# A change to a kernel

A Trainium2 kernel in raw Bass. Each change is traced through the code before it is run; then its result is given, and at the end why.

## The inputs

From the reference program:

~~~python
D_MODEL = 1024
BATCH = 1
SEQ = 512
DEPTH = 2
DEC_BATCH = 8
DEC_SEQ = 8
PAST_LEN = 4096
PAGE_SIZE = 128
N_MIXERS = 2
N_HEADS = 4
DK = D_MODEL // 8
DV = D_MODEL // 4
QK_W = N_HEADS * DK
V_W = N_HEADS * DV
CONV_W = 4
GATE_RANK = 16
GLA_NORMALIZER = 16.0
D_FF = ((8 * D_MODEL // 3 + 255) // 256) * 256
MLSTM_CHUNK = 64
GLA_CHUNK = 32
N_MLSTM = (DEPTH + 1) // 2
N_GLA = DEPTH // 2
EPS = 1e-6
kernel_name = 'hybrid_mlstm_gla_macaron_step'
_drawn_inputs = setup_inputs
def setup_inputs(seed: int = 0) -> dict:
    key = jax.random.key(seed)
    ks = jax.random.split(key, 24)
    nrm = lambda k, shape, s: jax.random.normal(k, shape, jnp.float32) * s
    mlstm_in_w = 2 * QK_W + 2 * V_W + 2 * N_HEADS
    gla_in_w = 2 * QK_W + 2 * V_W + GATE_RANK
    f_bias = jnp.linspace(3.0, 6.0, N_HEADS, dtype=jnp.float32)[None, :] + nrm(ks[15], (N_MLSTM, N_HEADS), 0.01)
    return {
        'x_prompt': nrm(ks[0], (BATCH, SEQ, D_MODEL), 1.0),
        'x_sample': nrm(ks[1], (DEC_BATCH, DEC_SEQ, D_MODEL), 1.0),
        'state_mlstm_C': nrm(ks[2], (N_MLSTM, DEC_BATCH, N_HEADS, DK, DV), 0.5),
        'state_mlstm_n': nrm(ks[3], (N_MLSTM, DEC_BATCH, N_HEADS, DK), 0.5),
        'state_mlstm_m': nrm(ks[4], (N_MLSTM, DEC_BATCH, N_HEADS), 0.5),
        'state_mlstm_conv': nrm(ks[5], (N_MLSTM, DEC_BATCH, CONV_W - 1, 2 * QK_W), 1.0),
        'state_gla_S': nrm(ks[6], (N_GLA, DEC_BATCH, N_HEADS, DK, DV), 0.5),
        'norm_w': 1.0 + nrm(ks[7], (DEPTH, 3, D_MODEL), 0.02),
        'final_norm_w': 1.0 + nrm(ks[8], (D_MODEL,), 0.02),
        'ffn_w_gate': nrm(ks[9], (DEPTH, 2, D_MODEL, D_FF), D_MODEL ** -0.5),
        'ffn_w_up': nrm(ks[10], (DEPTH, 2, D_MODEL, D_FF), D_MODEL ** -0.5),
        'ffn_w_down': nrm(ks[11], (DEPTH, 2, D_FF, D_MODEL), D_FF ** -0.5),
        'mlstm_w_in': nrm(ks[12], (N_MLSTM, D_MODEL, mlstm_in_w), D_MODEL ** -0.5),
        'mlstm_conv_w': nrm(ks[13], (N_MLSTM, CONV_W, 2 * QK_W), CONV_W ** -0.5),
        'mlstm_conv_b': nrm(ks[14], (N_MLSTM, 2 * QK_W), 0.01),
        'mlstm_b_i': nrm(ks[16], (N_MLSTM, N_HEADS), 0.1),
        'mlstm_b_f': f_bias,
        'mlstm_hnorm_w': 1.0 + nrm(ks[17], (N_MLSTM, V_W), 0.02),
        'mlstm_w_out': nrm(ks[18], (N_MLSTM, V_W, D_MODEL), V_W ** -0.5),
        'gla_w_in': nrm(ks[19], (N_GLA, D_MODEL, gla_in_w), D_MODEL ** -0.5),
        'gla_w_a2': nrm(ks[20], (N_GLA, GATE_RANK, QK_W), GATE_RANK ** -0.5),
        'gla_b_a': nrm(ks[21], (N_GLA, QK_W), 0.01),
        'gla_hnorm_w': 1.0 + nrm(ks[22], (N_GLA, V_W), 0.02),
        'gla_w_out': nrm(ks[23], (N_GLA, V_W, D_MODEL), V_W ** -0.5),
    }
def setup_inputs(seed=0):
    import zlib
    import numpy as np
    out = dict(_drawn_inputs(seed))
    spreads = {}
    factors = {'final_norm_w': 2.995, 'mlstm_hnorm_w': 3.27, 'gla_b_a': 8.0, 'gla_hnorm_w': 6.328}
    for name, (base, spread) in spreads.items():
        noise = np.random.default_rng([zlib.crc32(name.encode()), seed]).standard_normal(out[name].shape)
        drawn = base * np.exp(spread * noise) if base else spread * noise
        out[name] = __import__('jax').numpy.asarray(drawn.astype(out[name].dtype))
    for name, factor in factors.items():
        out[name] = (out[name] * factor).astype(out[name].dtype)
    return out
~~~

## The kernel

This version passes the check below. Parts that the changes do not touch are left out, as marked.

~~~python
import concourse.bass as bass
from concourse import mybir
from contextlib import ExitStack
import numpy as np
D_MODEL = 1024
SEQ, DEC_BATCH, DEC_SEQ = 512, 8, 8
N_HEADS, DK, DV = 4, 128, 256
CONV_W = 4
GATE_RANK = 16
GLA_NORMALIZER = 16.0
D_FF = 2816
EPS = 1e-6
P = 128
SAMPLE = DEC_BATCH * DEC_SEQ
TOK = SAMPLE + SEQ
HALF_TOK = TOK // 2
KT_X = D_MODEL // P
GROUPS = ((0, 8), (8, 8), (16, 6))
N_CH = SEQ // P
TT = 1 + N_CH
# ... lines 21 to 25 left out
NEG = -1e30
QK_SCALE = DK ** -0.5
# ... lines 28 to 34 stand in the diff
        for part in ("a", "mixer", "b"):
            norm = 3 * layer + ("a", "mixer", "b").index(part)
            if part == "mixer":
                for kind, pairs in (("QK", 4), ("MIX", 8), ("OUT", 4)):
                    out.append(dict(kind=kind, pairs=pairs, base=pair, mixer=layer, norm=norm, k=KT_X))
                    pair += pairs
# ... lines 41 to 51 stand in the diff
                out.append(dict(kind="D", pairs=4, base=pair, ffn=ffn, norm=norm, k=k, k0=k0,
                                group=g, hidden=hidden, last=g == len(GROUPS) - 1))
                pair += 4
    return out, pair
PHASES, N_PAIRS = schedule()
def constants():
    s, t = np.arange(P)[:, None], np.arange(P)[None, :]
    ident = np.eye(P, dtype=np.float32)
    ones = np.ones((P, P), np.float32)
# ... lines 61 to 73 left out
C_ID, C_ONE, C_CAUSAL, C_CAUSAL_S = 0, P, 2 * P, 3 * P
# ... lines 75 to 88 left out
UNIT = KT_X // 2 * P
# ... lines 90 to 97 left out
def program(nc, io):
# ... lines 99 to 101 left out
    with ctx:
        def sb(name, shape, dt=f32):
            return ctx.enter_context(nc.sbuf_tensor(name, shape, dt))
        def sem(name):
            return ctx.enter_context(nc.semaphore(name))
# ... lines 107 to 109 left out
        raw = sb("raw", [P, 2, RAW_ALL])
# ... lines 111 to 114 left out
        qt, kt = sb("qt", [P, N_HEADS, TOK]), sb("kt", [P, N_HEADS, TOK])
        og = sb("og", [P, KT_X, TOK])
        th_hi = inner.enter_context(nc.sbuf_tensor("th_hi", [P, 4, 4, HALF_TOK], f32r))
        inner.close()
# ... lines 119 to 125 stand in the diff
        level_mask = sb("level_mask", [P, len(LEVELS) + 1, P], mybir.dt.uint8)
        conv_w = inner.enter_context(nc.sbuf_tensor("conv_w", [P, KT_X, CONV_W + 1], f32))
# ... lines 128 to 156 left out
        ps = ctx.enter_context(nc.psum_tensor("ps", [P, 8, 512], f32))
# ... lines 158 to 163 left out
        ident, ones = cst[:, C_ID:C_ID + P], cst[:, C_ONE:C_ONE + P]
# ... lines 165 to 170 left out
        def T(i):
            return scratch[:, i, :]
        def T2(i):
            return scratch[:, i:i + 2, :]
        def cut2(ap):
            return ap.rearrange("p (c n) -> p c n", c=2)
# ... lines 177 to 202 left out
        def half_of(ap, c):
            return ap[..., c * HALF_TOK:(c + 1) * HALF_TOK]
# ... lines 205 to 209 left out
        def raw_w(half):
            return raw[:, half, 0:2 * UNIT]
        W12_AT, W11_AT, S3_AT, S1_AT, W22_AT = 0, UNIT, RAW_UP - UNIT, RAW_UP, RAW_UP + UNIT
        def raw_unit(half, at):
            return raw[:, half, at:at + UNIT]
# ... lines 215 to 221 stand in the diff
                return k // 2 + KT_X // 2 * (k % 2 if blk else 1 - k % 2)
            return k
        def sums_at(ph, i, half):
            return 16 * (ph["by_half"][half] + i + 1)
        def step(i, half):
            return (i, 1) if half == 0 else (i + 1, 0)
        FIRST, SECOND = slice(0, HALF_TOK), slice(HALF_TOK, TOK)
        U2_COPY, U4_COPY = T(3)[:, FIRST], T(3)[:, SECOND]
        PIECES = ((0, CUT), (CUT, TOK))
        raw_full = [sem(f"raw_full{s}") for s in range(4)]
        s3_full, sums_full = ([sem(f"{n}{half}") for half in range(2)] for n in ("s3_full", "sums_full"))
        x_in = [sem(f"x_in{i}") for i in range(4)]
        norm_in, const_in, state_in, state_out, out_done = (sem(n) for n in (
            "norm_in", "const_in", "state_in", "state_out", "out_done"))
        hi_done, lo_done, pe_done, psum_free = (sem(n) for n in ("hi_done", "lo_done", "pe_done", "psum_free"))
        tg_ready, silu_done, h_ready, hh_done, hl_ready = (sem(n) for n in (
            "tg_ready", "silu_done", "h_ready", "hh_done", "hl_ready"))
# ... lines 239 to 244 stand in the diff
            "xn_hi_done", "sq_done", "xn_ready", "ssq_done", "var_ready", "rstd_ready"))
        pre_ready, tap_done, conv_ready, tail_done, silu_qk, og_done, gate_hi_done, gate_lo_done = (
            sem(n) for n in ("pre_ready", "tap_done", "conv_ready", "tail_done", "silu_qk", "og_done",
                             "gate_hi_done", "gate_lo_done"))
        gates_done, gates_copied, rz_ready, rz_exp, rexp_ready, rexp_done, cols_done, cols_ready = (
            sem(n) for n in ("gates_done", "gates_copied", "rz_ready", "rz_exp", "rexp_ready", "rexp_done",
                             "cols_done", "cols_ready"))
        rows_out, bc_in, scores_done, ktok_done, e_ready, e_exp, qw_ready, ktok_ready, att_ready = (
            sem(n) for n in ("rows_out", "bc_in", "scores_done", "ktok_done", "e_ready", "e_exp", "qw_ready",
                             "ktok_ready", "att_ready"))
        u_done, states_ready, qn_ready, num_done, den_abs, den_ready, den_sq, ht_ready = (sem(n) for n in (
            "u_done", "states_ready", "qn_ready", "num_done", "den_abs", "den_ready", "den_sq", "ht_ready"))
        hsq_done, hsum_done, hvar_ready, hr_ready, y_ready, y_hi, y_lo, state_ready = (sem(n) for n in (
            "hsq_done", "hsum_done", "hvar_ready", "hr_ready", "y_ready", "y_hi", "y_lo", "state_ready"))
        lq_ready, lvl_done = ([sem(f"{n}{i}") for i in range(2)] for n in ("lq_ready", "lvl_done"))
# ... lines 260 to 262 left out
        zero_done, keys_b_done, hsq_sum, vs_hi_done, vs_lo_done, pool_chain = (
            sem(n) for n in ("zero_done", "keys_b_done", "hsq_sum", "vs_hi_done", "vs_lo_done", "pool_chain"))
# ... lines 265 to 269 left out
        N_CONST = len(io["small"]) - 1
        CONST_ALL = 16 * N_CONST
        block = ctx.enter_context(nc.Block())
        @block.sync
        def _(sp):
# ... lines 275 to 282 left out
            def load_mix(pair, mixer, first):
                for blk in range(2):
                    s = 2 * (pair % 2) + blk
                    sp.wait_ge(lo_done, 2 * pair + blk - 3)
                    sp.dma_start(raw_slot(s), io["w_mix"][32 * mixer + first + blk, :, :]).then_inc(raw_full[s], 16)
            def load(ph, i, s, first=False):
                n = 2 * ph["base"] + 4 * i + s
                if not first:
                    sp.wait_ge(lo_done, n - 3)
# ... lines 292 to 299 stand in the diff
                    .then_inc(s3_full[half], 16)
            def state_load(mixer, h):
                src, u = io["state_c"] if mixer == 0 else io["state_g"], N_HEADS * mixer + h
                if u:
                    sp.wait_ge(state_out, 32 * u)
                sp.dma_start(state_s[:, :, :], src[:, h, :, :].rearrange("b k v -> k b v")).then_inc(state_in, 16)
            def state_store(mixer, h):
                dst_s, dst_p = (io["c_s"], io["c_p"]) if mixer == 0 else (io["s_s"], io["s_p"])
                sp.wait_ge(state_ready, N_HEADS * mixer + h + 1)
                sp.dma_start(dst_s[:, h, :, :].rearrange("b k v -> k b v"), state_s[:, :, :]).then_inc(state_out, 16)
                sp.dma_start(dst_p[h, :, :], state[:, N_CH - 1, :]).then_inc(state_out, 16)
            def rows_load(row, dst, h):
                sp.dma_start(dst, io["rows"][row, h:h + 1, :].to_broadcast([P, TOK])).then_inc(bc_in, 16)
# ... lines 313 to 378 left out
            for dst, src in zip((cst[:, :], v_tok[:, 0, :], head_w[:, :, :], conv_w[:, :, :],
                                 conv_in[:, :, :, :], gate_raw, gate_bias[:, :], m_in[:, :],
                                 w_a2[:, :], b_a[:, :], n_in[:, :, :]), io["small"][1:]):
                sp.dma_start(dst, src).then_inc(const_in, 16)
            for j, ph in enumerate(PHASES):
# ... lines 384 to 386 left out
                if ph["kind"] == "OUT":
                    continue
                if ph["kind"] == "G" and ph["group"] == 0:
# ... lines 390 to 396 stand in the diff
                    for half in range(2):
                        for blk in range(2):
                            load(ph, i, 2 * half + blk)
                        if ph["kind"] == "G":
                            s3_start(ph, i, half)
            for c in range(2):
                for m in range(KT_X):
                    sp.wait_ge(final_ready, KT_X * c + m + 1)
                    sp.dma_start(half_of(io["y"][:, m, :], c), half_of(x[:, m, :], c)).then_inc(out_done, 16)
            sp.wait_ge(state_out, 32 * 2 * N_HEADS)
            sp.wait_ge(out_done, 16 * (3 + 2 * KT_X))
        @block.tensor
        def _(pe):
# ... lines 410 to 420 left out
            def feature_block(slot, bank, ks, src, k_all):
# ... lines 422 to 426 left out
                                        k == 0, k == k_all - 1)
# ... lines 428 to 434 stand in the diff
                for blk in range(2):
                    slot = 2 * half + blk
                    pe.wait_ge(lo_done, 2 * pair + blk + 1)
                    for cs in ((0,), (1,)) if by_bank and blk == 1 else ((0, 1),):
                        for k in range(ph["k"]):
# ... lines 440 to 445 stand in the diff
                            ws = slice(at * P, (at + 1) * P)
                            ins = split_product(out, (w_hi[:, slot, ws], w_lo[:, slot, ws]),
                                                (xh[:, k, :], xl[:, k, :]), k == 0, k == ph["k"] - 1)
                return ins
            def seven_pair(ph, i, half):
                m = 2 * i + half
                pair, w, b = ph["base"] + m, ph["seven"] + m, 4 * half
                even, odd = (lambda buf, k: buf[:, 2 * k, :]), (lambda buf, k: buf[:, 2 * k + 1, :])
# ... lines 454 to 477 left out
                product(U_W12, b, x_tiles(odd, 0), False).then_inc(product_done, 1)
# ... lines 479 to 487 left out
            def token_sums(norm):
                pe.wait_ge(ssq_done, 4 * (norm + 1))
                if norm == 0:
                    pe.wait_ge(const_in, CONST_ALL)
                for j in range(3):
# ... lines 493 to 498 stand in the diff
                    for half in range(2):
# ... lines 500 to 517 stand in the diff
                    ins = nc.tensor.matmul(ps[:, bank, c * P:(c + 1) * P], left[:, ts], right[:, ts],
                                           start=True, stop=True)
# ... lines 520 to 930 left out
            def last_down(ph):
# ... lines 932 to 950 left out
                early, last = range(ph["k"] - 1), range(ph["k"] - 1, ph["k"])
                pe.wait_ge(psum_free, base - 1)
                pe.wait_ge(hl_ready, ph["hidden"] - 1)
                piece(0, early)
                piece(1, early)
                pe.wait_ge(hl_ready, ph["hidden"])
                piece(0, last).then_inc(pe_done, 1)
                piece(1, last).then_inc(pe_done, 1)
                for j in range(2, 8):
                    pe.wait_ge(psum_free, base + j - 2)
                    piece(j, range(ph["k"])).then_inc(pe_done, 1)
# ... lines 962 to 968 stand in the diff
                elif ph["kind"] == "QK":
                    mix_qk(ph)
                elif ph["kind"] == "MIX":
# ... lines 972 to 977 left out
        def _(act):
# ... lines 979 to 1002 left out
            def weights_high(ph, i, half):
                pair = ph["base"] + 2 * i + half
                act.wait_ge(pe_done, pair - 1)
                act.wait_ge(raw_full[2 * half], 8 * (pair - half) + 16)
                nc.scalar.activation(w_hi[:, 2 * half, :], raw_w(half), ACT.Copy).then_inc(hi_done, 1)
            def sums_high(ph, i, half):
                w = ph["seven"] + 2 * i + half
                act.wait_ge(sums_full[half], sums_at(ph, i, half))
                unit_high(half, U_S3, raw_unit(half, S3_AT)).then_inc(unit_hi, 1)
                act.wait_ge(sum_ready, 2 * w + 1)
                unit_high(half, U_S2, s2(half)).then_inc(unit_hi, 1)
            def product_copy(dst, half):
                return nc.scalar.activation(dst, ps[:, 4 * half + 1, FIRST], ACT.Copy).then_inc(copy_done, 1)
            def seven_start(ph, i, half):
                w = ph["seven"] + 2 * i + half
                act.wait_ge(product_done, 6 * w + 1)
                product_copy(ps[:, 4 * half, FIRST], half)
                unit_high(half, U_S1, raw_unit(half, S1_AT)).then_inc(unit_hi, 1)
            def seven_rest(j, ph, i, half, last):
# ... lines 1022 to 1024 left out
                if not last:
                    weights_high(ph, *step(i, half))
                act.wait_ge(product_done, 6 * w + 3)
# ... lines 1028 to 1039 stand in the diff
                if ph["group"]:
                    act.wait_ge(pe_done, pair + 1)
                    nc.scalar.activation(cut2(T(0)), ps[:, b:b + 2, FIRST], ACT.Silu).then_inc(gate_done, 1)
                else:
                    act.wait_ge(gate_ready, ph["scaled"] + m + 1)
# ... lines 1045 to 1047 left out
                act.wait_ge(psum_free, pair + 1)
                nc.scalar.activation(h_hi[:, bass.ds(m, 1), :].rearrange("p o t -> p (o t)"), T(2), ACT.Copy)\
                    .then_inc(hh_done, 1)
            def t_high(ph, pp):
                n = 8 * ph["ffn"] + 2 * pp
                act.wait_ge(t_ready, n + 1)
                nc.scalar.activation(xn_hi[:, 2 * pp:2 * pp + 2, :], T2(3), ACT.Copy).then_inc(t_hi_done, 1)
# ... lines 1055 to 1057 left out
            def xn_high(norm, m):
                nc.scalar.activation(xn_hi[:, m, :], x[:, m, :], ACT.Copy, scale=norm_w[:, norm, m:m + 1])\
                    .then_inc(xn_hi_done, 1)
            def squares(norm, pp):
                if pp >= 2:
                    act.wait_ge(ssq_done, 4 * norm + pp - 1)
                nc.scalar.activation(T2(5) if pp == 0 else T2(3), x[:, 2 * pp:2 * pp + 2, :], ACT.Square)\
                    .then_inc(sq_done, 1)
# ... lines 1066 to 1071 stand in the diff
                act.wait_ge(tg_ready, q + 1)
                nc.scalar.activation(T(0), T(0), ACT.Silu).then_inc(silu_done, 1)
                if between:
                    between()
                act.wait_ge(h_ready, q + 1)
                nc.scalar.activation(h_hi[:, bass.ds(m, 1), :].rearrange("p o t -> p (o t)"), T(2), ACT.Copy)\
                    .then_inc(hh_done, 1)
            def u_even(ph, pp):
                act.wait_ge(ssq_done, 4 * ph["norm"] + 3)
                if pp >= 2:
# ... lines 1082 to 1087 stand in the diff
                    .then_inc(u_hi_done, 1)
            def g_phase(j, ph):
                n = ph["pairs"] // 2
                def seven_half(i, half, last=False):
                    seven_rest(j, ph, i, half, last)
                    seven_rows(ph, i, half, last)
                if ph["group"]:
                    seven_start(ph, 0, 0)
# ... lines 1096 to 1107 stand in the diff
                    split_next(j, 1, 0)
                    u_even(ph, 2)
                    u_high(ph, 1)
                    evac_g(ph, 1, 0)
# ... lines 1112 to 1122 left out
            def d_phase(j, ph):
                for pp in range(4):
                    if pp == 3 and not ph["last"]:
                        weights_high(PHASES[j + 1], 0, 0)
                        sums_high(PHASES[j + 1], 0, 0)
                    else:
                        split_next(j, pp // 2, pp % 2)
                    if ph["group"] == 0:
# ... lines 1131 to 1142 stand in the diff
                nc.scalar.activation(two(dst[0:n, :]), ps[0:n, 4:6, 0:HALF_TOK], ACT.Copy).then_inc(gates_copied, 1)
            def mlstm_conv(base):
                def first_tap(m):
                    if m % 2:
                        act.wait_ge(psum_free, base + m // 2 + 1)
# ... lines 1148 to 1152 left out
                    nc.scalar.activation(conv_out_at(m), buf[:, 0:CONV_OUT], ACT.Identity,
                                         bias=conv_w[:, w, CONV_W:CONV_W + 1], scale=conv_w[:, w, 0:1])\
# ... lines 1155 to 1285 left out
            def decay_parts(heads):
                for h in heads:
# ... lines 1288 to 1291 left out
                    for j, (a, b) in enumerate(PIECES):
                        nc.scalar.activation(dec(h)[:, a:b], ps[:, bank + j, 0:b - a], ACT.Abs, bias=b_a[:, h:h + 1])
                        ins = nc.scalar.activation(T(8 + h % 2)[:, a:b], ps[:, bank + j, 0:b - a], ACT.Relu,
                                                   bias=neg_b_a[:, h:h + 1], scale=-1.0)
# ... lines 1296 to 1317 left out
            def gla_mix(j, ph):
# ... lines 1319 to 1351 left out
                split_at(9)
# ... lines 1353 to 1366 stand in the diff
                    act.wait_ge(pe_done, base)
# ... lines 1368 to 1372 left out
                def half_squares(i):
                    c, pp = i // 4, i % 4
                    act.wait_ge(psum_free, base + i + 1)
                    if pp >= 2:
                        act.wait_ge(ssq_done, SSQ_LAST + 4 * c + pp - 1)
                    nc.scalar.activation(half_of(T2(5) if pp == 0 else T2(3), c), half_of(x[:, 2 * pp:2 * pp + 2, :], c),
                                         ACT.Square).then_inc(sq_done, 1)
                def half_root(c):
                    act.wait_ge(var_ready, N_NORMS + c)
                    nc.scalar.activation(half_of(rstd[:, :], c), half_of(T(7), c), ACT.Sqrt).then_inc(rstd_ready, 1)
# ... lines 1383 to 1388 left out
                half_root(0)
# ... lines 1390 to 1396 stand in the diff
                act.wait_ge(x_in[pp], 16)
                xn_high(0, 2 * pp)
                xn_high(0, 2 * pp + 1)
# ... lines 1400 to 1404 left out
            act.wait_ge(const_in, CONST_ALL)
            nc.scalar.activation(gate_hi[:, :], gate_raw, ACT.Copy).then_inc(gate_hi_done, 1)
            act_phases = {"G": g_phase, "D": d_phase, "OUT": mix_out}
            act_mixers = {"QK": (mlstm_qk, gla_qk), "MIX": (mlstm_mix, gla_mix)}
            for j, ph in enumerate(PHASES):
                if ph["base"] + ph["pairs"] == N_PAIRS:
                    last_down(j, ph)
                elif ph["kind"] in act_mixers:
                    act_mixers[ph["kind"]][ph["mixer"]](j, ph)
                else:
                    act_phases[ph["kind"]](j, ph)
# ... lines 1416 to 1421 stand in the diff
                    if ph["kind"] != "G" or ph["ffn"] != ffn:
                        continue
                    for m in range(ph["skip"], ph["pairs"]):
# ... lines 1425 to 1431 left out
            for u in range(2 * N_HEADS):
# ... lines 1433 to 1435 left out
                if u % N_HEADS == 0:
                    pool.wait_ge(rstd_ready, 2 if u == 0 else 5)
# ... lines 1438 to 1459 left out
        def _(dve):
# ... lines 1461 to 1484 left out
            def sum_2(ph, i, half):
                pair = ph["base"] + 2 * i + half
                dve.wait_ge(raw_full[2 * half], 8 * (pair - half) + 16)
                dve.wait_ge(sums_full[half], sums_at(ph, i, half))
                V.tensor_tensor(s2(half), raw_unit(half, S1_AT), raw_unit(half, W11_AT), ALU.add).then_inc(sum_ready, 1)
            def sum_4(ph, i, half):
                dve.wait_ge(sum_ready, 2 * (ph["seven"] + 2 * i + half) + 1)
                V.tensor_tensor(s4(half), raw_unit(half, W12_AT), s2(half), ALU.add).then_inc(sum_ready, 1)
            def weights_low(ph, i, half):
                dve.wait_ge(hi_done, 2 * (ph["base"] + 2 * i + half) + 1)
                V.tensor_tensor(w_lo[:, 2 * half, :], raw_w(half), w_hi[:, 2 * half, :].bitcast(f32), ALU.subtract)\
                    .then_inc(lo_done, 1)
            def sums_low(ph, i, half):
                w = ph["seven"] + 2 * i + half
                dve.wait_ge(unit_hi, 4 * w + 1)
                unit_low(half, U_S3, raw_unit(half, S3_AT)).then_inc(unit_lo, 1)
                dve.wait_ge(unit_hi, 4 * w + 2)
                unit_low(half, U_S2, s2(half)).then_inc(unit_lo, 1)
# ... lines 1503 to 1508 left out
            def rows_product(ph, i, half):
# ... lines 1510 to 1515 left out
                else:
                    dve.wait_ge(up_ready, ph["scaled"] + m + 1)
                    up = cut2(T(1))
                V.tensor_tensor(cut2(T(2)), cut2(T(0)), up, ALU.mult).then_inc(psum_free, 1)
            def rows_low(ph, i, half):
                m = 2 * i + half
                dve.wait_ge(psum_free, ph["base"] + m + 1)
                dve.wait_ge(hh_done, ph["hidden"] + m + 1)
# ... lines 1524 to 1526 left out
            def seven_pair(j, ph, i, half, before, last):
                pair, w, b = ph["base"] + 2 * i + half, ph["seven"] + 2 * i + half, 4 * half
# ... lines 1529 to 1540 stand in the diff
                    rows_low(ph, *before)
                dve.wait_ge(hi_done, 2 * pair + 2)
                unit_low(half, U_W22, raw_unit(half, W22_AT)).then_inc(lo_done, 1)
                if not last:
                    weights_low(ph, *after)
                dve.wait_ge(copy_done, 3 * w + 2)
                dve.wait_ge(product_done, 6 * w + 2)
                V.tensor_tensor(ps[:, b + 2, FIRST], ps[:, b + 3, FIRST], U2_COPY, ALU.add).then_inc(part_ready, 1)
                dve.wait_ge(unit_hi, 4 * w + 4)
                unit_low(half, U_S4, s4(half)).then_inc(unit_lo, 1)
# ... lines 1551 to 1569 stand in the diff
                V.scalar_tensor_tensor(T(1)[:, FIRST], odd[:, SECOND], w_odd, even[:, SECOND], ALU.mult, ALU.subtract)
                own(V.scalar_tensor_tensor(T(0)[:, SECOND], odd[:, SECOND], minus, T(0)[:, FIRST], ALU.mult,
                                           ALU.subtract))
                V.scalar_tensor_tensor(T(1)[:, SECOND], odd[:, FIRST], minus, T(0)[:, SECOND], ALU.mult,
                                       ALU.subtract).then_inc(u_sum, 1)
            def u_low(ph, pp):
                n = 4 * ph["ffn"] + pp
                dve.wait_ge(u_sum, n + 1)
                dve.wait_ge(u_hi_done, n + 1)
                if pp == 0 and ph["ffn"] % 2:
                    dve.wait_ge(state_out, 32 * N_HEADS * (ph["ffn"] // 2 + 1))
# ... lines 1581 to 1586 stand in the diff
                even, odd = T(3), T(4)
# ... lines 1588 to 1590 left out
                V.tensor_tensor(T2(3), T2(3), bcast_mid(rstd[:, :], 2), ALU.mult).then_inc(t_ready, 1)
# ... lines 1592 to 1605 left out
            def xn_low(norm, m):
                dve.wait_ge(xn_hi_done, KT_X * norm + m + 1)
                V.scalar_tensor_tensor(xn_lo[:, m, :], x[:, m, :], norm_w[:, norm, m:m + 1],
                                       xn_hi[:, m, :].bitcast(f32), ALU.mult, ALU.subtract).then_inc(xn_ready, 1)
            def add_squares(norm, pp):
                dve.wait_ge(sq_done, 4 * norm + pp + 1)
                if pp:
                    if pp > 1:
                        dve.wait_ge(ssq_done, 4 * norm + pp - 1)
                    V.tensor_tensor(T2(5), T2(5), T2(3), ALU.add).then_inc(ssq_done, 1)
                if pp == 3:
                    dve.wait_ge(ssq_done, 4 * norm + 3)
                    V.tensor_tensor(T(5), T(5), T(6), ALU.add).then_inc(ssq_done, 1)
# ... lines 1619 to 1622 left out
            def norm_rstd(n):
                norm_variance()
                dve.wait_ge(rstd_ready, n + 1)
            def evac_g(ph, i, half):
                m = 2 * i + half
                q = ph["plain"] + m
                pair = ph["base"] + m
                b = 4 * half
                V.tensor_tensor(cut2(T(0)), ps[:, b:b + 2, 0:HALF_TOK], cut2(rstd[:, :]), ALU.mult)\
                    .then_inc(tg_ready, 1)
                V.scalar_tensor_tensor(cut2(T(1)), ps[:, b + 2:b + 4, 0:HALF_TOK], -1.0, cut2(rstd[:, :]), ALU.mult,
                                       ALU.mult).then_inc(psum_free, 1)
                dve.wait_ge(psum_free, pair + 1)
                dve.wait_ge(silu_done, q + 1)
                V.tensor_tensor(T(2), T(0), T(1), ALU.mult).then_inc(h_ready, 1)
                dve.wait_ge(hh_done, ph["hidden"] + m + 1)
                hh = h_hi[:, bass.ds(m, 1), :].rearrange("p o t -> p (o t)").bitcast(f32)
                V.tensor_tensor(h_lo[:, bass.ds(m, 1), :].rearrange("p o t -> p (o t)"), T(2), hh, ALU.subtract)\
                    .then_inc(hl_ready, 1)
            def g_phase(j, ph):
                n = ph["pairs"] // 2
                if ph["group"]:
                    seven_pair(j, ph, 0, 0, None, False)
                    seven_pair(j, ph, 0, 1, (0, 0), False)
# ... lines 1647 to 1652 stand in the diff
                        if m < 4:
                            split_next(j, i, half)
                        if sums is not None:
                            u_sums(ph, sums)
                            u_low(ph, sums)
                        if m == 4:
# ... lines 1659 to 1665 stand in the diff
                seven_pair(j, ph, n - 1, 1, (n - 1, 0), True)
                if ph["group"] == 0:
# ... lines 1668 to 1670 left out
            def add_to_x(ph, pp, scale, final):
                dve.wait_ge(pe_done, ph["base"] + pp + 1)
                b = 4 * (pp % 2)
                xs = x[:, 2 * pp:2 * pp + 2, :].rearrange("p m (c n) -> p (m c) n", c=2)
                ins = V.scalar_tensor_tensor(xs, ps[:, b:b + 4, 0:HALF_TOK], scale, xs, ALU.mult, ALU.add)
# ... lines 1676 to 1681 stand in the diff
                        after = PHASES[j + 1], 0, 0
                        sums_early(*after)
                    else:
                        split_next(j, pp // 2, pp % 2)
                    if ph["group"] == 0:
                        for n in ((0, 1), (2,), (3,), ())[pp]:
# ... lines 1688 to 1698 stand in the diff
                return V.scalar_tensor_tensor(out, z, 0.0, t, ALU.min, ALU.subtract)
            def row_logits():
# ... lines 1701 to 1790 left out
            def gla_qk(j, ph):
                for pp in range(4):
# ... lines 1793 to 1800 left out
                    for blk in range(2):
                        b = 4 * (pp % 2) + 2 * blk
                        dst, scale = (kt[:, pp, :], 1.0) if blk else (qt[:, pp, :], QK_SCALE)
# ... lines 1804 to 2007 left out
            def gla_mix(j, ph):
# ... lines 2009 to 2118 left out
                take_sample_updates(1, 3, 0, 4)
# ... lines 2120 to 2133 stand in the diff
                    for blk in range(2):
                        slot = 2 * (pp % 2) + blk
# ... lines 2136 to 2138 left out
                def half_add(i):
                    c, pp, bank = i // 4, i % 4, 2 * (i % 3)
                    dve.wait_ge(pe_done, base + i + 1)
                    xs = half_of(x[:, 2 * pp:2 * pp + 2, :], c)
                    V.scalar_tensor_tensor(xs, ps[:, bank:bank + 2, 0:HALF_TOK], -0.5, xs, ALU.mult, ALU.add)\
                        .then_inc(psum_free, 1)
                def half_sum(i):
                    c, pp = i // 4, i % 4
                    dve.wait_ge(sq_done, 4 * (N_NORMS - 1) + i + 1)
# ... lines 2148 to 2262 left out
    for group in (arrays, small):
# ... lines 2264 to 2284 left out
~~~

## The check

Each version is built for the chip and then run in the instruction-level simulator with its race detector on. The run must end, and the outputs must be finite and agree with the reference within bounds. A version can fail by a data race, a semaphore race, a deadlock, NaN or inf, wrong values, a read of memory that it has not written, or a refusal by the build. The simulator fills memory that was never written with NaN and refuses most reads of bytes that still belong to an earlier tile.

## Change 1, to the kernel above

~~~diff
--- before.py
+++ after.py
@@ -28,7 +28,7 @@
 D_MAX = 1e12
 N_NORMS = 7
 SSQ_LAST = 4 * (N_NORMS - 1)
-SEVEN_FROM = 5
+PLAIN = (5, 1, 1, 1)
 def schedule():
     out, pair, hidden, seven, by_half = [], 0, 0, 0, [0, 0]
     for layer in range(2):
@@ -41,11 +41,11 @@
                 continue
             ffn = 2 * layer + (part == "b")
             for g, (k0, k) in enumerate(GROUPS):
-                skip = 0 if g else SEVEN_FROM
+                skip = 0 if g else PLAIN[ffn]
                 skipped = [(skip + 1 - half) // 2 for half in range(2)]
                 out.append(dict(kind="G", pairs=k, base=pair, ffn=ffn, norm=norm, k=KT_X, k0=k0,
-                                group=g, hidden=hidden, seven=seven - skip, plain=SEVEN_FROM * ffn,
-                                scaled=(GROUPS[0][1] - SEVEN_FROM) * ffn - SEVEN_FROM, skip=skip,
+                                group=g, hidden=hidden, seven=seven - skip, plain=sum(PLAIN[:ffn]), skip=skip,
+                                scaled=sum(GROUPS[0][1] - n for n in PLAIN[:ffn]) - skip,
                                 by_half=[by_half[half] - skipped[half] for half in range(2)]))
                 pair, hidden, seven = pair + k, hidden + k, seven + k - skip
                 by_half = [by_half[half] + k // 2 - skipped[half] for half in range(2)]
@@ -119,7 +119,8 @@
         v_tok = sb("v_tok", [P, TT, N_HEADS * DV])
         scratch = sb("scratch", [P, 10, TOK])
         rstd = sb("rstd", [P, TOK])
-        rstd_tok = sb("rstd_tok", [P, TT])
+        rstd_eps = sb("rstd_eps", [P, TT + 1])
+        rstd_tok, eps = rstd_eps[:, 0:TT], rstd_eps[:, TT:TT + 1]
         norm_w = sb("norm_w", [P, N_NORMS, KT_X])
         head_w = sb("head_w", [P, 2, KT_X])
         cst = sb("cst", [P, C_ALL])
@@ -215,7 +216,7 @@
         def s2(half):
             return T(8 + half)[:, 0:UNIT]
         def s4(half):
-            return T(6 + half)[:, 0:UNIT]
+            return T(7 - half)[:, 0:UNIT]
         U_W12, U_W11, U_S2, U_S3, U_S1, U_S4, U_W22 = 0, 1, 2, 3, 1, 2, 3
         def weight_at(kind, blk, k):
             if kind == "G":
@@ -239,6 +240,7 @@
         sum_ready, unit_hi, unit_lo, product_done, copy_done, part_ready, gate_done = (sem(n) for n in (
             "sum_ready", "unit_hi", "unit_lo", "product_done", "copy_done", "part_ready", "gate_done"))
         t_ready, t_hi_done, t_lo_done = (sem(n) for n in ("t_ready", "t_hi_done", "t_lo_done"))
+        feed_done = sem("feed_done")
         even_ready, u_sum, u_hi_done, u_lo_done, gate_ready, up_ready = (sem(n) for n in (
             "even_ready", "u_sum", "u_hi_done", "u_lo_done", "gate_ready", "up_ready"))
         xn_hi_done, sq_done, xn_ready, ssq_done, var_ready, rstd_ready = (sem(n) for n in (
@@ -292,8 +294,8 @@
                 sp.dma_start(raw_slot(s, ph["k"] * P),
                              block_source(ph, i, s).rearrange("o p n -> p (o n)")).then_inc(raw_full[s], 16)
             def s3_start(ph, i, half):
-                if ph["group"] == 0:
-                    sp.wait_ge(rstd_ready, ph["norm"] + 1)
+                if ph["group"] == 0 and ph["ffn"] % 2:
+                    sp.wait_ge(psum_free, ph["base"] - 3)
                 m = ph["ffn"] * (D_FF // P) + ph["k0"] + 2 * i + half
                 sp.dma_start(raw_unit(half, S3_AT),
                              io["w_gu"][bass.ds(m, 1), :, UNIT:2 * UNIT].rearrange("o p n -> p (o n)"))\
@@ -390,7 +392,7 @@
                     for m in range(2 if j == 0 else 0, ph["pairs"]):
                         for blk in range(2):
                             load(ph, m // 2, 2 * (m % 2) + blk)
-                        if m >= SEVEN_FROM:
+                        if m >= ph["skip"]:
                             s3_start(ph, m // 2, m % 2)
                     continue
                 with sp.Fori(0, ph["pairs"] // 2) as i:
@@ -428,7 +430,7 @@
                 return ins
             XN = (lambda k: xn_hi[:, k, :], lambda k: xn_lo[:, k, :])
             Y = (lambda k: h_lo[:, k, :], lambda k: h_hi[:, k // 2 + N_HEADS * (k % 2), :])
-            def feature_pair(ph, i, half, by_bank=False):
+            def feature_pair(ph, i, half, by_bank=False, first_norm=False):
                 pair = ph["base"] + 2 * i + half
                 xh, xl = (h_hi, h_lo) if ph["kind"] == "D" else (xn_hi, xn_lo)
                 waits = src_waits(ph) if half == 0 else []
@@ -440,6 +442,8 @@
                             for kk, s, v in waits:
                                 if blk == 0 and kk == k:
                                     pe.wait_ge(s, v)
+                            if first_norm and blk == 1 and k == (KT_X // 2 if ph["ffn"] else KT_X - 1):
+                                feed_sums(ph["norm"])
                             out = [(ps[:, 4 * half + 2 * blk + c, 0:HALF_TOK],
                                     slice(c * HALF_TOK, (c + 1) * HALF_TOK)) for c in cs]
                             at = weight_at(ph["kind"], blk, k)
@@ -493,6 +497,13 @@
                     ins = nc.tensor.matmul(ps[:, j, HALF_TOK:HALF_TOK + 192], ones, T(5)[:, 192 * j:192 * (j + 1)],
                                            start=True, stop=True)
                 return ins
+            def feed_sums(norm):
+                pe.wait_ge(ssq_done, 4 * (norm + 1))
+                if norm == 0:
+                    pe.wait_ge(const_in, CONST_ALL)
+                for c in range(2):
+                    ins = nc.tensor.matmul(ps[:, 5 + 2 * c, FIRST], ones, half_of(T(5), c), start=True, stop=True)
+                ins.then_inc(feed_done, 1)
             def phase(ph):
                 consumer = ph["kind"] == "G" and ph["group"] == 0
                 def iteration(i, first_norm=False, bank_wait=True, by_bank=(), seven=()):
@@ -500,18 +511,28 @@
                         pair = ph["base"] + 2 * i + half
                         if bank_wait:
                             pe.wait_ge(psum_free, pair - 1)
-                        ins = seven_pair(ph, i, half) if half in seven else feature_pair(ph, i, half, half in by_bank)
+                        if half in seven:
+                            ins = seven_pair(ph, i, half)
+                        else:
+                            ins = feature_pair(ph, i, half, half in by_bank, first_norm and half == 0)
+                        ins.then_inc(pe_done, 1)
                         if first_norm and half == 0:
-                            ins = token_sums(ph["norm"])
-                        ins.then_inc(pe_done, 1)
-                if consumer:
+                            pe.wait_ge(var_ready, ph["norm"] + 1)
+                if consumer and ph["skip"] > 1:
                     iteration(0, first_norm=True, bank_wait=ph["base"] > 0, by_bank=(1,))
                     iteration(1)
                     iteration(2, seven=(1,))
                     iteration(3, seven=(0, 1))
+                elif consumer:
+                    iteration(0, first_norm=True, seven=(1,))
+                    with pe.Fori(1, ph["pairs"] // 2) as i:
+                        iteration(i, seven=(0, 1))
+                elif ph["kind"] == "D":
+                    iteration(0, by_bank=(0,))
+                    iteration(1)
                 else:
                     with pe.Fori(0, ph["pairs"] // 2) as i:
-                        iteration(i, seven=(0, 1) if ph["kind"] == "G" else ())
+                        iteration(i, seven=(0, 1))
             def pairwise(bank, bank_s, left, right):
                 for c in range(N_CH):
                     ts = slice(SAMPLE + c * P, SAMPLE + (c + 1) * P)
@@ -962,7 +983,7 @@
                     if j == 4:
                         sums(0)
                 sums(1)
-            pe.wait_ge(zero_done, 1)
+            pe.wait_ge(zero_done, 2)
             for ph in PHASES:
                 if ph["base"] + ph["pairs"] == N_PAIRS:
                     last_down(ph)
@@ -1028,12 +1049,12 @@
                 product_copy(U2_COPY, half)
                 act.wait_ge(sum_ready, 2 * w + 2)
                 unit_high(half, U_S4, s4(half)).then_inc(unit_hi, 1)
-                if not last:
-                    sums_high(ph, *step(i, half))
                 act.wait_ge(product_done, 6 * w + 5)
                 product_copy(U4_COPY, half)
                 if last:
                     split(PHASES[j + 1], 0, 0)
+                else:
+                    sums_high(ph, *step(i, half))
             def seven_rows(ph, i, half, last):
                 m = 2 * i + half
                 w, pair, b = ph["seven"] + m, ph["base"] + m, 4 * half
@@ -1066,6 +1087,13 @@
             def norm_root(n):
                 act.wait_ge(var_ready, n + 1)
                 nc.scalar.activation(rstd[:, :], T(7), ACT.Sqrt).then_inc(rstd_ready, 1)
+            def feed_log(ph):
+                act.wait_ge(feed_done, ph["ffn"] + 1)
+                nc.scalar.activation(cut2(T(7)), ps[:, 5:8:2, FIRST], ACT.Ln, bias=eps, scale=1.0 / D_MODEL)\
+                    .then_inc(var_ready, 1)
+            def feed_root(n):
+                act.wait_ge(var_ready, n + 1)
+                nc.scalar.activation(rstd[:, :], T(7), ACT.Exp, scale=-0.5).then_inc(rstd_ready, 1)
             def evac_g(ph, i, half, between=None):
                 m = 2 * i + half
                 q = ph["plain"] + m
@@ -1082,6 +1110,14 @@
                     act.wait_ge(u_sum, 4 * ph["ffn"] + pp - 1)
                 nc.scalar.activation(T(3 + pp % 2), x[:, 2 * pp, :], ACT.Copy,
                                      scale=norm_w[:, ph["norm"], 2 * pp:2 * pp + 1]).then_inc(even_ready, 1)
+            def early_even(ph, pp):
+                n = 4 * ph["ffn"] + pp
+                if pp:
+                    act.wait_ge(u_sum, n)
+                nc.scalar.activation(T(2), x[:, 2 * pp, :], ACT.Copy,
+                                     scale=norm_w[:, ph["norm"], 2 * pp:2 * pp + 1]).then_inc(even_ready, 1)
+            def feeds(j):
+                return j + 1 < len(PHASES) and PHASES[j + 1]["kind"] == "G" and PHASES[j + 1]["skip"] == 1
             def u_high(ph, pp):
                 act.wait_ge(u_sum, 4 * ph["ffn"] + pp + 1)
                 nc.scalar.activation(th_hi[:, :, pp, :], T2(0).rearrange("p a (c n) -> p (a c) n", c=2), ACT.Copy)\
@@ -1096,12 +1132,24 @@
                     with act.Fori(0, n - 1) as i:
                         seven_half(i, 0)
                         seven_half(i, 1)
+                elif ph["skip"] == 1:
+                    u_high(ph, 3)
+                    weights_high(ph, 0, 1)
+                    sums_high(ph, 0, 1)
+                    feed_log(ph)
+                    feed_root(ph["norm"])
+                    evac_g(ph, 0, 0, lambda: seven_start(ph, 0, 1))
+                    seven_half(0, 1)
+                    with act.Fori(1, n - 1) as i:
+                        seven_half(i, 0)
+                        seven_half(i, 1)
                 else:
                     split_next(j, 0, 0)
                     u_even(ph, 0)
                     u_even(ph, 1)
                     u_high(ph, 0)
-                    norm_root(ph["norm"])
+                    feed_log(ph)
+                    feed_root(ph["norm"])
                     evac_g(ph, 0, 0)
                     split_next(j, 0, 1)
                     evac_g(ph, 0, 1)
@@ -1131,12 +1179,18 @@
                         for n in ((0, 1), (2,), (3,), ())[pp]:
                             t_high(ph, n)
                     if ph["last"]:
-                        norm = ph["norm"] + 1
-                        act.wait_ge(psum_free, ph["base"] + pp + 1)
-                        if norm < N_NORMS - 1:
-                            xn_high(norm, 2 * pp)
-                            xn_high(norm, 2 * pp + 1)
-                        squares(norm, pp)
+                        x_ready(j, ph, pp)
+            def x_ready(j, ph, pp):
+                norm = ph["norm"] + 1
+                if pp and feeds(j):
+                    u_high(PHASES[j + 1], pp - 1)
+                act.wait_ge(psum_free, ph["base"] + pp + 1)
+                if norm < N_NORMS - 1:
+                    xn_high(norm, 2 * pp)
+                    xn_high(norm, 2 * pp + 1)
+                squares(norm, pp)
+                if feeds(j):
+                    early_even(PHASES[j + 1], pp)
             def gates_copy(mixer):
                 act.wait_ge(gates_done, mixer + 1)
                 n, dst = (GATES, T(8)) if mixer == 0 else (GATE_RANK, T(2))
@@ -1353,14 +1407,10 @@
                 root(1, 3)
                 high(1, 3)
             def mix_out(j, ph):
-                norm = ph["norm"] + 1
                 for pp in range(4):
                     if pp:
                         split_next(j, pp // 2, pp % 2)
-                    act.wait_ge(psum_free, ph["base"] + pp + 1)
-                    xn_high(norm, 2 * pp)
-                    xn_high(norm, 2 * pp + 1)
-                    squares(norm, pp)
+                    x_ready(j, ph, pp)
             def last_down(j, ph):
                 base, n = ph["base"], ph["k"] * P
                 def late_split(pp):
@@ -1390,7 +1440,7 @@
                 for i in range(5, 8):
                     half_squares(i)
                 half_root(1)
-            act.wait_ge(zero_done, 1)
+            act.wait_ge(zero_done, 2)
             nc.scalar.activation(rstd[SAMPLE:P, 0:1], vs_lo[SAMPLE:P, 0:1].bitcast(f32), ACT.Copy)
             act.wait_ge(norm_in, 16)
             for pp in range(4):
@@ -1416,6 +1466,8 @@
         @block.gpsimd
         def _(pool):
             G = nc.gpsimd
+            G.memset(eps, EPS).then_inc(zero_done, 1)
+            pool.wait_ge(zero_done, 1)
             G.memset(vs_lo[SAMPLE:P, :].bitcast(f32), 0.0).then_inc(zero_done, 1)
             def weight_sums(ffn):
                 for ph in PHASES:
@@ -1529,12 +1581,8 @@
                 after = step(i, half)
                 if before and ph["group"] == 0:
                     rows_scale(ph, *before)
-                if not last:
-                    sum_2(ph, *after)
                 if before:
                     rows_product(ph, *before)
-                if not last:
-                    sum_4(ph, *after)
                 dve.wait_ge(unit_hi, 4 * w + 3)
                 unit_low(half, U_S1, raw_unit(half, S1_AT)).then_inc(unit_lo, 1)
                 if before:
@@ -1551,19 +1599,23 @@
                 if last:
                     split(PHASES[j + 1], 0, 0, (0,))
                 else:
-                    sums_low(ph, *after)
+                    sum_2(ph, *after)
                 dve.wait_ge(copy_done, 3 * w + 3)
                 V.tensor_tensor(ps[:, b + 3, FIRST], ps[:, b + 3, FIRST], U4_COPY, ALU.add).then_inc(part_ready, 1)
                 if last:
                     split(PHASES[j + 1], 0, 0, (1,))
+                else:
+                    sum_4(ph, *after)
+                    sums_low(ph, *after)
             def sums_early(ph, i, half):
+                weights_low(ph, i, half)
                 sum_2(ph, i, half)
                 sum_4(ph, i, half)
-                weights_low(ph, i, half)
                 sums_low(ph, i, half)
             def u_sums(ph, pp):
                 n = 4 * ph["ffn"] + pp
-                even, odd, w_odd = T(3 + pp % 2), x[:, 2 * pp + 1, :], norm_w[:, ph["norm"], 2 * pp + 1:2 * pp + 2]
+                even = T(3 + pp % 2) if ph["skip"] > 1 else T(2)
+                odd, w_odd = x[:, 2 * pp + 1, :], norm_w[:, ph["norm"], 2 * pp + 1:2 * pp + 2]
                 minus = neg_w[:, ph["ffn"], pp:pp + 1]
                 dve.wait_ge(even_ready, n + 1)
                 own(V.tensor_tensor(T(0)[:, FIRST], even[:, FIRST], even[:, SECOND], ALU.subtract))
@@ -1581,6 +1633,8 @@
                 V.tensor_tensor(th_lo[:, :, pp, :], T2(0).rearrange("p a (c n) -> p (a c) n", c=2),
                                 th_hi[:, :, pp, :].bitcast(f32), ALU.subtract).then_inc(u_lo_done, 1)
                 dve.wait_ge(u_lo_done, n + 1)
+            def feeds(j):
+                return j + 1 < len(PHASES) and PHASES[j + 1]["kind"] == "G" and PHASES[j + 1]["skip"] == 1
             def t_sums(ph, pp):
                 n = 8 * ph["ffn"] + 2 * pp
                 xs = slice(2 * pp, 2 * pp + 2)
@@ -1647,6 +1701,16 @@
                     with dve.Fori(1, n - 1) as i:
                         seven_pair(j, ph, i, 0, (i - 1, 1), False)
                         seven_pair(j, ph, i, 1, (i, 0), False)
+                elif ph["skip"] == 1:
+                    u_low(ph, 3)
+                    sums_early(ph, 0, 1)
+                    dve.wait_ge(pe_done, ph["base"] + 1)
+                    dve.wait_ge(rstd_ready, ph["norm"] + 1)
+                    evac_g(ph, 0, 0)
+                    seven_pair(j, ph, 0, 1, None, False)
+                    with dve.Fori(1, n - 1) as i:
+                        seven_pair(j, ph, i, 0, (i - 1, 1), False)
+                        seven_pair(j, ph, i, 1, (i, 0), False)
                 else:
                     for m, sums in enumerate((0, None, 1, 2, 3)):
                         i, half = m // 2, m % 2
@@ -1659,7 +1723,7 @@
                             sums_early(ph, 2, 1)
                         dve.wait_ge(pe_done, ph["base"] + m + 1)
                         if m == 0:
-                            norm_rstd(ph["norm"])
+                            dve.wait_ge(rstd_ready, ph["norm"] + 1)
                         evac_g(ph, i, half)
                     seven_pair(j, ph, 2, 1, None, False)
                 seven_pair(j, ph, n - 1, 0, (n - 2, 1), False)
@@ -1676,6 +1740,16 @@
                 ins.then_inc(psum_free, 1)
                 if final:
                     dve.wait_ge(psum_free, ph["base"] + pp + 1)
+            def x_ready(j, ph, pp):
+                norm = ph["norm"] + 1
+                if norm < N_NORMS - 1:
+                    xn_low(norm, 2 * pp)
+                    xn_low(norm, 2 * pp + 1)
+                add_squares(norm, pp)
+                if feeds(j):
+                    if pp:
+                        u_low(PHASES[j + 1], pp - 1)
+                    u_sums(PHASES[j + 1], pp)
             def d_phase(j, ph):
                 for pp in range(4):
                     if pp == 3 and not ph["last"]:
@@ -1688,11 +1762,7 @@
                             t_sums(ph, n)
                     add_to_x(ph, pp, -0.5, final=ph["last"])
                     if ph["last"]:
-                        norm = ph["norm"] + 1
-                        if norm < N_NORMS - 1:
-                            xn_low(norm, 2 * pp)
-                            xn_low(norm, 2 * pp + 1)
-                        add_squares(norm, pp)
+                        x_ready(j, ph, pp)
             def log_sigmoid_in(z, t):
                 return V.scalar_tensor_tensor(t, z, -1.0, z, ALU.mult, ALU.min)
             def log_sigmoid_out(out, z, t):
@@ -2120,14 +2190,11 @@
                 low(1, 3)
                 take_sample_updates(1, 3, 1, 6)
             def mix_out(j, ph):
-                norm = ph["norm"] + 1
                 for pp in range(4):
                     if pp:
                         split_next(j, pp // 2, pp % 2)
                     add_to_x(ph, pp, 1.0, final=True)
-                    xn_low(norm, 2 * pp)
-                    xn_low(norm, 2 * pp + 1)
-                    add_squares(norm, pp)
+                    x_ready(j, ph, pp)
             def last_down(j, ph):
                 base, n = ph["base"], ph["k"] * P
                 def late_split(pp):
~~~

### Trace

1. The diff, in order.
   - `PLAIN = (5,1,1,1)` replaces `SEVEN_FROM`; `skip`, `plain` and `scaled` follow it.
   - `rstd_eps` holds `rstd_tok` and `eps`.
   - `s4(half)` becomes `T(7 - half)`.
   - `feed_done` is new.
   - `s3_start` waits on `psum_free` for odd ffn only.
   - SP's S3 loads start at `ph["skip"]`.
   - PE: `feed_sums` writes banks 5 and 7 inside `feature_pair`; group 0 gets a register loop for skip 1; D is unrolled.
   - `zero_done` waits go to 2.
   - ACT: `sums_high` moves after the U4 copy; `feed_log`, `feed_root`, `early_even` and `x_ready` are new.
   - Pool: a memset of `eps`.
   - DVE `seven_pair`: `sum_2` and `sum_4` move later. `sums_early`: `weights_low` moves first.
   - DVE: T(2) as `even`, `x_ready`, and a skip 1 branch.

2. Schedule counts. For ffn 1, `plain` = 5, so pair 0 has q = 5, following 0..4. `scaled` = 3 - 1 = 2, so m = 1 waits for 4, after ffn 0's three. `skipped` = [1, 0], so `by_half` for half 0 at i = 1 gives 16 * (old + 1), and for half 1 at i = 0 the same. These indices are contiguous.

3. `eps`: the pool memset raises `zero_done` to 1, the pool waits for it, and the second memset makes 2. ACT waits for 2 before any phase, so `bias=eps` is written before `feed_log`. It is a [P, 1] f32 SBUF operand, legal for an activation. The tensor grows by 4 bytes.

4. `feed_sums` in banks 5 and 7: could the previous phase's last pair still be read there? `pe.wait_ge(psum_free, pair - 1)` alone leaves pair base - 1 open. `pe.wait_ge(ssq_done, 4 * (norm + 1))` comes after the last `add_to_x`, which closes it. The current pair accumulates in banks 0 to 3, so no open group shares a zero region, which the Trainium skill's PSUM page gives as the whole bank in the written quadrants. Pair 1 writes banks 4 to 7 only after `var_ready`, which `feed_log` raises after reading. With start=True and 288 columns each matmul fits its bank.

5. `var_ready` is now raised by ACT for feeding norms and by DVE for mixer norms. Norm 0 gives 1, and norm 1's increment follows a whole ffn of dependencies, so the two sources are ordered. The final half root waits for `N_NORMS + 0` = 7, after six earlier norms plus one. This agrees.

6. `x_ready`: ACT at pp does `u_high(pp-1)`, the `psum_free` wait, the xn copies, `squares`, then `early_even(pp)`. DVE does `xn_low`, `add_squares(pp)`, `u_low(pp-1)`, `u_sums(pp)`. For pp = 1, `u_high(0)` needs `u_sum` from DVE's pp = 0, already issued. `u_low(0)` needs `u_hi_done`, issued earlier on ACT. `early_even(1)` needs `u_sum` 1 and overwrites T(2) after its reader. No cycle appears. `u_low` keeps the `state_out` wait for th_lo; SP's state-store placement is in left-out lines.

7. Could PE's final `else` run `seven_pair` for an OUT phase? `feature_pair` picks h tiles only for D, and `Y` is a separate source, so OUT does not suit that path; the dispatch itself is left out. D and group 0 have their own branches.

8. `s4(1)` = T(6): `add_squares` pp = 3 reads T(6) earlier on the same engine, and DVE then waits on `u_lo_done`, raised by its own later `u_low(ph, 3)`, before `sums_early(ph, 0, 1)`. `s4(0)` = T(7) is written after DVE waited on `rstd_ready`, hence after `feed_root` read it. Both uses are ordered.

9. Now the reordered sums. `weights_low` reads `raw_w(half)` = `raw[:, half, 0:2 * UNIT]` and increments `lo_done`. `sum_2` reads `raw_unit(half, W11_AT)` at UNIT, and `sum_4` reads W12 at 0: the same block 0 slot. Which increment lets SP reload that slot? `load` has n = 2 * base + 4 * i + s, so n = 2 * pair + blk, and waits `lo_done >= n - 3`. For pair p and blk 0 this is 2 * (p - 2) + 1, exactly the increment of `weights_low` for pair p - 2.

10. Real numbers, ffn 0, base 0. `sums_early(ph, 2, 1)` handles pair 5, half 1. `weights_low` waits `hi_done >= 11` and brings `lo_done` to 2 * 5 + 1 = 11. Pair 7, s = 2, has n = 14 and waits `lo_done >= 11`. That DMA writes raw half 1, block 0, as pair 5 did. Yet `sum_2` and `sum_4` for pair 5 are issued after `weights_low`, so both reads of W11 and W12 follow the increment that frees the slot. Before the change both sums came before `weights_low`, and its increment covered them.

11. Does another wait hold SP back? Just before pair 7 block 0, SP issues pair 6's loads, waiting for `lo_done` up to 10, and `s3_start(6)`, which for ffn 0 has no wait now. `load` runs directly from its `lo_done` wait to `dma_start`. `sums_full` and `raw_full` hold back DVE, not SP. `sum_2` waits `raw_full[2] >= 8 * 4 + 16` = 48, a lower bound that a later load does not break. `sum_ready` is waited on by ACT and DVE in the printed lines, never by SP there. Nothing printed orders the DMA after the sums.

12. Middle trip. In `seven_pair`, `weights_low(ph, *after)` comes before `unit_low` S4, then `sum_2(ph, *after)`, then a `copy_done` wait, then `sum_4`. For `after` = pair 10, `lo_done` reaches 21 at `weights_low`, and pair 12 block 0 waits for 21. `sum_4` additionally waits for PE and ACT work (`copy_done` 3w + 3), so the window is long and the overwrite may really land first. The last trip skips `after`, but the D phase's `sums_early(*after)` repeats step 10's pattern.

13. The block 1 slot (S1, W22) needs lo_done 2 * (p - 2) + 2, raised by W22's `unit_low`, which is issued after the sums for that pair. S1 is safe. S3 is reloaded after that block 1 load, so it is safe too. The exposure is W12 and W11 only.

14. Weighing: the feeding sums, the eps bias and the T(2) reuse are closed by the quoted waits. The slot release before `sum_2` and `sum_4` is unordered by semaphores on every schedule, first in ffn 0 at pair 5 against pair 7's load. The race detector should report it before any wrong value is compared. The forecast is a data race on `raw`.

Verdict before the run: it fails with a data race (chance of passing: 9 in 100).

### Result

The version failed with a data race.

~~~text
RaceCondition: Single-core race (core 0)
WRITE(raw) without proper synchronization with prior op READ(raw) which is DVE instruction #66, but this WRITE is only synchronized with DVE instructions through #65. The current op is SDMA packets on HWDGE queue of SP (qSPDynamicHW) engines 0,1,2,3,4,5,6,7,8,9,10,11,12,13,14,15 (#32 on engine 0).
Prior Instruction I-18403 : DVE TensorTensor wait:S[sums_full1]>=16 out=[dt.float32@scratch_set+5184:[[5760, 128], [1, 512]]] in=[dt.float32@raw_set+4224:[[5248, 128], [1, 512]], dt.float32@raw_set+3136:[[5248, 128], [1, 512]]] op=AluOpType.add  update:S[sum_ready]++1
Current Instruction I-95 :  SP DMACopy wait:S[lo_done]>=11 out=[dt.float32@raw_set+2624:[[5248, 128], [1, 1024]]] in=[dt.float32@in_w_gu_set+1835008:[[2048, 128], [1, 1024]]] queue=qSPDynamicHW mode=Copy oob_is_err=True cce_op=AluOpType.bypass single_packet=False ant_dge_precooked=True  update:S[raw_full2]+=16
~~~

## Trying a fix

Steps 9, 10 and 12 found this: `lo_done>=11` releases the SP write into `raw` although DVE read #66, the half 1 `sum_2`, follows instruction #65. Both `sums_early` and `seven_pair` must read W11 and W12 before `weights_low` increments.

~~~diff
--- before.py
+++ after.py
@@ -1590,6 +1590,4 @@
                 dve.wait_ge(hi_done, 2 * pair + 2)
                 unit_low(half, U_W22, raw_unit(half, W22_AT)).then_inc(lo_done, 1)
-                if not last:
-                    weights_low(ph, *after)
                 dve.wait_ge(copy_done, 3 * w + 2)
                 dve.wait_ge(product_done, 6 * w + 2)
@@ -1607,9 +1605,10 @@
                 else:
                     sum_4(ph, *after)
+                    weights_low(ph, *after)
                     sums_low(ph, *after)
             def sums_early(ph, i, half):
-                weights_low(ph, i, half)
                 sum_2(ph, i, half)
                 sum_4(ph, i, half)
+                weights_low(ph, i, half)
                 sums_low(ph, i, half)
             def u_sums(ph, pp):
~~~

Both sums now precede the `lo_done` increment that SP waits for, so block 0 cannot be reloaded under them. Counts and the order of increments stay as they were. The later `weights_low` delays only the next pair's products; the current pair's `part_ready` does not depend on it, so a deadlock is unlikely. The remaining risk is a fault hidden so far, in the early `th_hi` and `th_lo` writes or the left-out Pool lines. Chance of passing: 77 in 100.

The patched version passed the check.

The run confirms that the sums now precede the release of W11 and W12; it did not test each hunk alone or run the patched version on a chip. The patch cures the fault and gives up the early `weights_low`. "must read" is too strong: an SP wait on `sum_ready` could also serve. "delays only the next pair's products" omits SP's reload. "order of increments" holds within each semaphore, but not between them: both `sum_ready` increments now precede the `lo_done` increment of `weights_low`.

## Why change 1 failed

The rule comes from the code and the message: the increment that frees a buffer must follow its last read, or the reload must wait for something else that does. In the kernel before the change, both sums stood before `weights_low`, so its increment covered their reads. A chip could be harmed too: the DMA waits only for `lo_done`, and a late sum would add the wrong weights. No run on a chip is shown.

The trace in hindsight. The forecast before the first run was right. Steps 9 and 10 decided it, and they hold.

Step 12 is false in its example: "For `after` = pair 10". Group 0 of ffn 0 holds pairs 0 to 7, its D phase pairs 8 to 11, and group 1 starts at 12, so pair 10 never reaches `seven_pair`. A true case is pair 14: `lo_done` 29, awaited by pair 16's block 0. The reordering it describes is real.

Step 7 leans on a left-out dispatch. The patched version keeps that dispatch, the feeding sums, the `eps` bias and the T(2) reuse, and it passed, which bears them out in the simulator only.

To carry over. When a change moves an instruction whose increment lets a DMA reload a buffer, list every read of that buffer, on every engine and through other views of the same bytes. Check that each still comes before that increment, or before something else that the reload waits for.
